# A change to a kernel

A Trainium2 kernel in Tile. Each change is traced through the code before it is run; then its result is given, and at the end why.

## The inputs

From the reference program:

~~~python
D_MODEL = 2048
BATCH = 1
SEQ = 256
DEPTH = 1
PLE_DIM = 256
D_CONV = D_MODEL // 2
CONV_K = 3
D_REC = D_MODEL // 2
HG_HEAD_DIM = 128
HG_HEADS = D_REC // HG_HEAD_DIM
HG_VDIM = D_REC // HG_HEADS
CHUNK = 64
EPS = 1e-6
LB_FLOOR = 1e-30
IN_SPLITS = [D_CONV, D_CONV, D_CONV, D_CONV,
             D_REC, D_REC, D_REC, D_REC,
             D_MODEL, D_MODEL]
IN_COLS = sum(IN_SPLITS)
kernel_name = "hybrid_shortconv_hgrn2_gated_merge"
_drawn_inputs = setup_inputs
def setup_inputs(seed: int = 0) -> dict:
    key = jax.random.key(seed)
    ks = jax.random.split(key, 16)
    f32 = jnp.float32
    nrm = lambda k, shp: jax.random.normal(k, shp, f32)
    return {
        "x": nrm(ks[0], (BATCH, SEQ, D_MODEL)),
        "p": nrm(ks[1], (DEPTH, BATCH, SEQ, PLE_DIM)),
        "norm_mix_g": 1.0 + 0.02 * nrm(ks[2], (DEPTH, D_MODEL)),
        "w_in": nrm(ks[3], (DEPTH, D_MODEL, IN_COLS)) * D_MODEL ** -0.5,
        "conv_w": nrm(ks[4], (DEPTH, CONV_K, D_CONV)) * CONV_K ** -0.5,
        "lb_param": 0.1 * nrm(ks[5], (DEPTH, D_REC)),
        "hg_norm_g": 1.0 + 0.02 * nrm(ks[6], (DEPTH, D_REC)),
        "w_a_out": nrm(ks[7], (DEPTH, D_CONV, D_MODEL)) * D_CONV ** -0.5,
        "w_b_out": nrm(ks[8], (DEPTH, D_REC, D_MODEL)) * D_REC ** -0.5,
        "w_o": nrm(ks[9], (DEPTH, D_MODEL, D_MODEL)) * D_MODEL ** -0.5,
        "ple_norm_g": 1.0 + 0.02 * nrm(ks[10], (DEPTH, D_MODEL)),
        "w_ple_gate": nrm(ks[11], (DEPTH, D_MODEL, D_MODEL)) * D_MODEL ** -0.5,
        "w_ple_proj": nrm(ks[12], (DEPTH, PLE_DIM, D_MODEL)) * PLE_DIM ** -0.5,
        "final_norm_g": 1.0 + 0.02 * nrm(ks[13], (D_MODEL,)),
    }
def setup_inputs(seed=0):
    import zlib
    import numpy as np
    out = dict(_drawn_inputs(seed))
    spreads = {}
    factors = {'norm_mix_g': 4.066,
     'hg_norm_g': 64.0,
     'ple_norm_g': 64.0,
     'final_norm_g': 7.689,
     'p': 8.0,
     'w_ple_gate': 8.0,
     'w_ple_proj': 8.0}
    for name, (base, spread) in spreads.items():
        noise = np.random.default_rng([zlib.crc32(name.encode()), seed]).standard_normal(out[name].shape)
        drawn = base * np.exp(spread * noise) if base else spread * noise
        out[name] = __import__('jax').numpy.asarray(drawn.astype(out[name].dtype))
    for name, factor in factors.items():
        out[name] = (out[name] * factor).astype(out[name].dtype)
    return out
~~~

## The kernel

This version passes the check below.

~~~python
from contextlib import ExitStack
import numpy as np
import concourse.bass as bass
import concourse.tile as tile
from concourse import mybir
from concourse._compat import with_exitstack
from concourse.masks import make_identity
F32 = mybir.dt.float32
F32R = mybir.dt.float32r
AF = mybir.ActivationFunctionType
ALU = mybir.AluOpType
PSUM = bass.MemoryType.PSUM
P = 128
T = 256
NT = T // P
D = 2048
KT = D // P
DC = 1024
DR = 1024
NH = 8
CW = 512
PLE = 256
EPS = 1e-6
LB_FLOOR = 1e-30
LB_MAX = 1.0 - 1e-6
SCAN = 64
LEVELS = [128, 64, 32, 16, 8, 4, 2]
_FIELD = {"c": 0, "b": 2, "xa": 4, "za": 6, "q": 8, "f": 10, "iv": 12, "og": 14, "ga": 16, "gb": 20}
IN_ORDER = [(n, j) for j in range(2) for n in ("f", "q", "iv", "og", "c", "xa", "za", "b")]
IN_ORDER += [(n, j) for j in range(4) for n in ("ga", "gb")]
PRM_GMIX, PRM_GPLE, PRM_GHG, PRM_LB, PRM_CONV = 0, 16, 32, 40, 48
PRM_N = 72
@with_exitstack
def hybrid_kernel(ctx, tc, xT, x, pT, prm, gfin, masks, w_in, w_a, w_b, w_o, w_pg, w_pp, out):
    nc = tc.nc
    const = ctx.enter_context(tc.tile_pool(name="const", bufs=1))
    wp = ctx.enter_context(tc.tile_pool(name="wp", bufs=1))
    small = ctx.enter_context(tc.tile_pool(name="small", bufs=1))
    ps = ctx.enter_context(tc.tile_pool(name="ps", bufs=1, space=PSUM))
    big = ctx.enter_context(tc.tile_pool(name="big", bufs=1))
    pools, closers = {}, {}
    def open_pool(name, side):
        closers[name] = ExitStack()
        pools[name] = closers[name].enter_context(
            tc.tile_pool(name=name, bufs=1, side=side, reuse_waits="tile")
        )
    def close_pool(name):
        closers.pop(name).close()
        del pools[name]
    open_pool("branch", "right")
    open_pool("tmp1", "right")
    state = {"tmp": "tmp1"}
    uid = [0]
    def nm(s):
        uid[0] += 1
        return f"{s}_{uid[0]}"
    def t4(tag="t4", bufs=None):
        bufs = bufs or {"tmp1": 9, "tmp2": 5, "tmp3": 5}[state["tmp"]]
        return pools[state["tmp"]].tile([P, 1024], F32, tag=tag, bufs=bufs, name=nm(tag))
    def bank(tag):
        return ps.tile([P, CW], F32, tag=tag, bufs=4, name=nm(tag))
    def sc(n, tag="sc", bufs=12):
        return small.tile([P, n], F32, tag=tag, bufs=bufs, name=nm(tag))
    class Weights:
        def __init__(self, dram):
            self.dram = dram
    stream = []
    loaded = {}
    parts = {}
    def load(pos):
        w, g, c = stream[pos]
        nch = w.shape[2]
        key = (id(w), g, c // 2)
        if key not in loaded:
            loaded[key] = wp.tile([P, 2, 2 * CW], F32, tag="raw", bufs=3, name=nm("raw"))
            if nch > 1 and pos >= 4:
                nc.sync.dma_start(out=loaded[key], in_=w[g, :, c : c + 2, :])
        if nch == 1 or pos < 4:
            nc.sync.dma_start(out=loaded[key][:, c % 2, :], in_=w[g, :, c, :])
        return loaded[key]
    def split(pos):
        w, g, c = stream[pos]
        src = load(pos)[:, c % 2, :]
        hi = wp.tile([P, 2 * CW], F32R, tag="whi", bufs=4, name=nm("whi"))
        lo = wp.tile([P, 2 * CW], F32R, tag="wlo", bufs=4, name=nm("wlo"))
        nc.scalar.activation(out=hi, in_=src, func=AF.Copy)
        nc.vector.tensor_tensor(out=lo, in0=src, in1=hi.bitcast(F32), op=ALU.subtract)
        parts[pos] = (hi, lo)
    prm_t = const.tile([P, PRM_N], F32, name="prm_t")
    nc.scalar.dma_start(out=prm_t, in_=prm)
    ident = const.tile([P, P], F32, name="ident")
    make_identity(nc, ident)
    mhalf = const.tile([P, 8], F32, name="mhalf")
    nc.gpsimd.memset(mhalf, -0.5)
    carry = const.tile([P, 1024], F32, name="carry")
    nc.gpsimd.memset(carry, 1.0)
    nc.gpsimd.memset(carry.rearrange("p (n c) -> p n c", c=SCAN)[:, :, 0:1], 0.0)
    mask_t = const.tile([P, len(LEVELS) + 1, P], mybir.dt.int32, name="mask_t")
    def gain(base, k):
        return prm_t[:, base + k : base + k + 1]
    def operand(pool, tag, n):
        return tuple(pool.tile([P, n, T], F32R, tag=tag + x, bufs=1, name=nm(tag + x)) for x in "hl")
    def put(op, k, src, scale=None):
        hi, lo = op[0][:, k, :], op[1][:, k, :]
        if scale is None:
            nc.scalar.activation(out=hi, in_=src, func=AF.Copy)
            nc.vector.tensor_tensor(out=lo, in0=src, in1=hi.bitcast(F32), op=ALU.subtract)
        else:
            nc.scalar.activation(out=hi, in_=src, func=AF.Identity, scale=scale)
            nc.vector.scalar_tensor_tensor(
                out=lo, in0=src, scalar=scale, in1=hi.bitcast(F32), op0=ALU.mult, op1=ALU.subtract
            )
    def rsqrt_of(ss, n, width, tag):
        v = sc(n, tag + "v", 2)
        nc.vector.tensor_scalar(
            out=v, in0=ss, scalar1=1.0 / width, scalar2=EPS, op0=ALU.mult, op1=ALU.add
        )
        r = sc(n, tag + "r", 2)
        nc.gpsimd.tensor_tensor(out=r, in0=v, in1=mhalf[:, :n], op=ALU.pow)
        return r
    def transposed(src, j_of, tag="s"):
        banks = []
        for half in range(2):
            b = bank(tag)
            for i in range(2):
                c = half * 2 + i
                for t in range(NT):
                    nc.tensor.transpose(
                        b[:, i * T + t * P : i * T + (t + 1) * P],
                        src[:, t * CW + c * P : t * CW + (c + 1) * P],
                        ident,
                    )
            banks.append(b)
        return banks
    def scaled(psum, dst):
        for t in range(NT):
            nc.scalar.activation(
                out=dst[:, t * CW : (t + 1) * CW], in_=psum[t], func=AF.Identity,
                scale=state["rstd1"][:, t : t + 1],
            )
    def sig(psum, dst):
        for t in range(NT):
            nc.scalar.activation(
                out=dst[:, t * CW : (t + 1) * CW], in_=psum[t], func=AF.Sigmoid,
                scale=state["rstd1"][:, t : t + 1],
            )
    def times(psum, other, dst):
        for t in range(NT):
            s = slice(t * CW, (t + 1) * CW)
            nc.vector.scalar_tensor_tensor(
                out=dst[:, s], in0=psum[t], scalar=state["rstd1"][:, t : t + 1], in1=other[:, s],
                op0=ALU.mult, op1=ALU.mult,
            )
    def ep_f(j, psum):
        fl = t4()
        scaled(psum, fl)
        yield
        bk = transposed(fl, None)
        yield
        sg, sn = t4(), t4()
        for h in range(2):
            s = slice(h * 512, (h + 1) * 512)
            nc.scalar.activation(out=sg[:, s], in_=bk[h], func=AF.Sigmoid)
            nc.scalar.activation(out=sn[:, s], in_=bk[h], func=AF.Sigmoid, scale=-1.0)
        yield
        kT = t4("kT", 1)
        for h in range(4):
            s = slice(h * T, (h + 1) * T)
            hd = j * 4 + h
            nc.vector.tensor_scalar(
                out=sg[:, s], in0=sg[:, s], scalar1=state["oml"][:, hd : hd + 1],
                scalar2=state["lbm"][:, hd : hd + 1], op0=ALU.mult, op1=ALU.add,
            )
            nc.vector.tensor_scalar(
                out=kT[:, s], in0=sn[:, s], scalar1=state["oml"][:, hd : hd + 1], scalar2=None,
                op0=ALU.mult,
            )
        yield
        lf = t4()
        nc.scalar.activation(out=lf, in_=sg, func=AF.Ln)
        yield
        b = t4("b", 1)
        nc.vector.tensor_tensor_scan(
            out=b, data0=carry, data1=lf, initial=0.0, op0=ALU.mult, op1=ALU.add
        )
        state["kT", j], state["b", j] = kT, b
    def ep_q(j, psum):
        sg, qt = t4(), t4()
        sig(psum, sg)
        times(psum, sg, qt)
        yield
        yield
        bk = transposed(qt, None)
        yield
        qT = t4("qT", 1)
        for h in range(2):
            nc.vector.tensor_copy(out=qT[:, h * 512 : (h + 1) * 512], in_=bk[h])
        state["qT", j] = qT
    def ep_iv(j, psum):
        v = t4("v", 1)
        scaled(psum, v)
        state["v", j] = v
        yield
    def ep_og(j, psum):
        sg, o = t4(), t4("og", 1)
        sig(psum, sg)
        times(psum, sg, o)
        state["og", j] = o
        yield
        yield
        yield from hgrn(j)
    def hgrn(j):
        kT, qT, b, v, og = (state[n, j] for n in ("kT", "qT", "b", "v", "og"))
        a = pools["tmp1"].tile([P, 2, 4, P], F32, tag="a", bufs=1, name=nm("a"))
        nc.gpsimd.memset(a, 0.0)
        aoff = pools["tmp1"].tile([P, 4, P], F32, tag="aoff", bufs=1, name=nm("aoff"))
        def products(lhs, rhs):
            bk = [bank("s") for _ in range(2)]
            for blk in range(2):
                for h in range(4):
                    s = slice(h * T + blk * P, h * T + (blk + 1) * P)
                    nc.tensor.matmul(
                        bk[blk][:, h * P : (h + 1) * P], lhs[:, s], rhs[:, s], start=True, stop=True
                    )
            return bk
        def keep(bk, lev):
            m = mask_t[:, lev : lev + 1, :].to_broadcast([P, 4, P])
            for blk in range(2):
                nc.vector.copy_predicated(
                    out=a[:, blk], mask=m, data=bk[blk].rearrange("p (h t) -> p h t", h=4)
                )
        def halves(ap, B):
            r = ap.rearrange("p (n two h) -> p n two h", two=2, h=B // 2)
            return r[:, :, 0, :], r[:, :, 1, :]
        def level(B, bb):
            n, h = 1024 // B, B // 2
            e, X = t4(), t4("X", 2)
            bl, br = halves(bb, B)
            el, er = halves(e, B)
            ref = bl[:, :, h - 1 : h].to_broadcast([P, n, h])
            if h > 1:
                nc.vector.tensor_tensor(out=el, in0=bl, in1=ref, op=ALU.subtract)
            else:
                nc.vector.memset(el, 0.0)
            if B > SCAN:
                src = br
            else:
                nc.gpsimd.tensor_tensor(out=er, in0=br, in1=ref, op=ALU.subtract)
                src = er
            nc.scalar.activation(out=el, in_=el, func=AF.Exp, scale=-1.0)
            nc.scalar.activation(out=er, in_=src, func=AF.Exp)
            xl, xr = halves(X, B)
            kl, _ = halves(kT, B)
            _, qr = halves(qT, B)
            nc.vector.tensor_tensor(out=xl, in0=el, in1=kl, op=ALU.mult)
            nc.gpsimd.tensor_tensor(out=xr, in0=er, in1=qr, op=ALU.mult)
            return X
        bk = products(kT, qT)
        yield
        yield
        keep(bk, len(LEVELS))
        X = level(LEVELS[0], b)
        yield
        yield
        for i in range(len(LEVELS)):
            nxt = level(LEVELS[i + 1], b) if i + 1 < len(LEVELS) else None
            bk = products(X, X)
            yield
            yield
            keep(bk, i)
            yield
            X = nxt
        b2 = t4()
        bv = b.rearrange("p (n two c) -> p n two c", two=2, c=SCAN)
        b2v = b2.rearrange("p (n two c) -> p n two c", two=2, c=SCAN)
        nc.gpsimd.tensor_copy(out=b2v[:, :, 0, :], in_=bv[:, :, 0, :])
        nc.vector.tensor_tensor(
            out=b2v[:, :, 1, :], in0=bv[:, :, 1, :],
            in1=bv[:, :, 0, SCAN - 1 : SCAN].to_broadcast([P, 8, SCAN]), op=ALU.add,
        )
        X = level(T, b2)
        yield
        yield
        bo = bank("s")
        for h in range(4):
            nc.tensor.matmul(
                bo[:, h * P : (h + 1) * P], X[:, h * T : h * T + P], X[:, h * T + P : (h + 1) * T],
                start=True, stop=True,
            )
        yield
        nc.vector.tensor_copy(out=aoff.rearrange("p h t -> p (h t)"), in_=bo)
        yield
        yield
        o = [bank("s") for _ in range(2)]
        for h in range(4):
            hs = slice(h * P, (h + 1) * P)
            nc.tensor.matmul(o[0][:, hs], a[:, 0, h, :], v[:, h * P : (h + 1) * P], start=True, stop=True)
            nc.tensor.matmul(o[1][:, hs], aoff[:, h, :], v[:, h * P : (h + 1) * P], start=True, stop=False)
            nc.tensor.matmul(
                o[1][:, hs], a[:, 1, h, :], v[:, CW + h * P : CW + (h + 1) * P], start=False, stop=True
            )
        yield
        osb, sq, yb = t4(), t4(), t4()
        ss = sc(8, "ssh", 2)
        for t in range(NT):
            s = slice(t * CW, (t + 1) * CW)
            nc.scalar.activation(out=osb[:, s], in_=o[t], func=AF.Copy)
        yield
        nc.gpsimd.tensor_tensor(out=sq, in0=osb, in1=osb, op=ALU.mult)
        yield
        nc.vector.tensor_reduce(
            out=ss, in_=sq.rearrange("p (n d) -> p n d", d=P), axis=mybir.AxisListType.X, op=ALU.add
        )
        rh = rsqrt_of(ss, 8, P, "rh")
        yield
        for n in range(8):
            s = slice(n * P, (n + 1) * P)
            nc.vector.scalar_tensor_tensor(
                out=yb[:, s], in0=osb[:, s], scalar=rh[:, n : n + 1], in1=og[:, s],
                op0=ALU.mult, op1=ALU.mult,
            )
        yield
        yield
        bk = transposed(yb, None)
        yield
        for h in range(2):
            for i in range(2):
                k = j * 4 + h * 2 + i
                put(state["ybT"], k, bk[h][:, i * T : (i + 1) * T], gain(PRM_GHG, k))
    def ep_c(j, psum):
        c = t4()
        scaled(psum, c)
        state["c", j] = c
        yield
    def ep_xa(j, psum):
        cx = t4()
        times(psum, state["c", j], cx)
        yield
        yield
        bk = transposed(cx, None)
        yield
        cv = t4("cv", 1)
        for h in range(2):
            for i in range(2):
                n = h * 2 + i
                k = j * 4 + n
                d, s = cv[:, n * T : (n + 1) * T], bk[h][:, i * T : (i + 1) * T]
                def w(tap):
                    c = PRM_CONV + tap * 8 + k
                    return prm_t[:, c : c + 1]
                nc.vector.tensor_scalar(out=d, in0=s, scalar1=w(2), scalar2=None, op0=ALU.mult)
                for back, tap in ((1, 1), (2, 0)):
                    nc.vector.scalar_tensor_tensor(
                        out=d[:, back:], in0=s[:, : T - back], scalar=w(tap), in1=d[:, back:],
                        op0=ALU.mult, op1=ALU.add,
                    )
            yield
        state["cv", j] = cv
    def ep_za(j, psum):
        sg, zs = t4(), t4()
        sig(psum, sg)
        times(psum, sg, zs)
        state["zs", j] = zs
        yield
    def ep_b(j, psum):
        bz = t4()
        times(psum, state["zs", j], bz)
        yield
        yield
        bk = transposed(bz, None)
        yield
        ya = t4()
        for h in range(2):
            s = slice(h * 512, (h + 1) * 512)
            nc.vector.tensor_tensor(out=ya[:, s], in0=state["cv", j][:, s], in1=bk[h], op=ALU.mult)
        yield
        hi, lo = (x[:, j * 4 : (j + 1) * 4, :].rearrange("p k t -> p (k t)") for x in state["yaT"])
        nc.scalar.activation(out=hi, in_=ya, func=AF.Copy)
        nc.vector.tensor_tensor(out=lo, in0=ya, in1=hi.bitcast(F32), op=ALU.subtract)
    def ep_ga(j, psum):
        g = t4("ga", 2)
        sig(psum, g)
        state["ga", j] = g
        yield
    def ep_gb(j, psum):
        g = t4("gb", 2)
        sig(psum, g)
        state["gb", j] = g
        yield
    def ep_a(j, psum):
        g = state["ga", j]
        for t in range(NT):
            s = slice(t * CW, (t + 1) * CW)
            nc.vector.tensor_tensor(out=g[:, s], in0=g[:, s], in1=psum[t], op=ALU.mult)
        yield
    def ep_bb(j, psum):
        ga, gb = state["ga", j], state["gb", j]
        for t in range(NT):
            s = slice(t * CW, (t + 1) * CW)
            nc.vector.tensor_tensor(out=gb[:, s], in0=gb[:, s], in1=psum[t], op=ALU.mult)
        nc.gpsimd.tensor_tensor(out=gb, in0=ga, in1=gb, op=ALU.add)
        yield
        yield
        bk = transposed(gb, None)
        yield
        for h in range(2):
            k = j * 4 + h * 2
            hi, lo = (x[:, k : k + 2, :].rearrange("p k t -> p (k t)") for x in state["mT"])
            nc.scalar.activation(out=hi, in_=bk[h], func=AF.Copy)
            nc.vector.tensor_tensor(out=lo, in0=bk[h], in1=hi.bitcast(F32), op=ALU.subtract)
    def ep_o(j, psum):
        xs = state["x"]
        src = t4()
        for t in range(NT):
            d = xs[:, t, j * CW : (j + 1) * CW]
            nc.vector.tensor_tensor(out=d, in0=d, in1=psum[t], op=ALU.add)
            nc.scalar.activation(
                out=src[:, t * CW : (t + 1) * CW], in_=d, func=AF.Square,
                accum_out=state["ss2"][:, t * 4 + j : t * 4 + j + 1],
            )
        yield
        bk = []
        for half in range(2):
            b = bank("s")
            for i in range(2):
                c = j * 4 + half * 2 + i
                for t in range(NT):
                    nc.tensor.transpose(
                        b[:, i * T + t * P : i * T + (t + 1) * P], xs[:, t, c * P : (c + 1) * P], ident
                    )
            bk.append(b)
        yield
        for h in range(2):
            for i in range(2):
                k = j * 4 + h * 2 + i
                put(state["x1T"], k, bk[h][:, i * T : (i + 1) * T], gain(PRM_GPLE, k))
        if j == 3:
            tot = sc(2, "tot2", 1)
            nc.vector.tensor_reduce(
                out=tot, in_=state["ss2"].rearrange("p (t j) -> p t j", t=NT),
                axis=mybir.AxisListType.X, op=ALU.add,
            )
            state["rstd2"] = rsqrt_of(tot, NT, D, "r2")
    def ep_pp(j, psum):
        pw = t4("pw", 2)
        for t in range(NT):
            nc.scalar.activation(out=pw[:, t * CW : (t + 1) * CW], in_=psum[t], func=AF.Copy)
        state["pw", j] = pw
        yield
    def ep_pg(j, psum):
        xs, pw, gt = state["x"], state["pw", j], t4()
        junk = t4()
        for t in range(NT):
            s = slice(t * CW, (t + 1) * CW)
            d = xs[:, t, j * CW : (j + 1) * CW]
            nc.scalar.activation(
                out=gt[:, s], in_=psum[t], func=AF.Sigmoid, scale=state["rstd2"][:, t : t + 1]
            )
            nc.vector.tensor_tensor(out=gt[:, s], in0=gt[:, s], in1=pw[:, s], op=ALU.mult)
            nc.vector.tensor_tensor(out=d, in0=d, in1=gt[:, s], op=ALU.add)
            nc.scalar.activation(
                out=junk[:, s], in_=d, func=AF.Square,
                accum_out=state["ss3"][:, t * 4 + j : t * 4 + j + 1],
            )
        yield
        for t in range(NT):
            d = xs[:, t, j * CW : (j + 1) * CW]
            eng = nc.vector if j == 3 else nc.gpsimd
            eng.tensor_tensor(out=d, in0=d, in1=state["gfin"][:, j * CW : (j + 1) * CW], op=ALU.mult)
        if j == 3:
            tot = sc(2, "tot3", 1)
            nc.vector.tensor_reduce(
                out=tot, in_=state["ss3"].rearrange("p (t j) -> p t j", t=NT),
                axis=mybir.AxisListType.X, op=ALU.add,
            )
            r = rsqrt_of(tot, NT, D, "r3")
            for t in range(NT):
                for h in range(2):
                    d = xs[:, t, h * 1024 : (h + 1) * 1024]
                    if h == 0:
                        nc.scalar.activation(out=d, in_=d, func=AF.Identity, scale=r[:, t : t + 1])
                    else:
                        nc.vector.tensor_scalar(
                            out=d, in0=d, scalar1=r[:, t : t + 1], scalar2=None, op0=ALU.mult
                        )
                    nc.sync.dma_start(out=out[:, t, h * 1024 : (h + 1) * 1024], in_=d)
    epilogues = {
        "f": ep_f, "q": ep_q, "iv": ep_iv, "og": ep_og, "c": ep_c, "xa": ep_xa, "za": ep_za, "b": ep_b,
        "ga": ep_ga, "gb": ep_gb, "A": ep_a, "B": ep_bb, "O": ep_o, "PG": ep_pg, "PP": ep_pp,
    }
    groups = []
    for n, (kind, j) in enumerate(IN_ORDER):
        groups.append((kind, j, w_in, n, "hT"))
        if kind == "gb":
            groups.append(("A", j, w_a, j, "yaT"))
            groups.append(("B", j, w_b, j, "ybT"))
    groups += [("O", j, w_o, j, "mT") for j in range(4)]
    for j in range(4):
        groups.append(("PP", j, w_pp, j, "pT"))
        groups.append(("PG", j, w_pg, j, "x1T"))
    steps = []
    for gi, (kind, j, w, g, op) in enumerate(groups):
        for c in range(w.shape[2]):
            stream.append((w, g, c))
            steps.append((gi, c))
    state["hT"] = operand(big, "x", KT)
    LEAD = 3
    xraw = []
    for i in range(4):
        r = t4()
        for n in range(2):
            k = 4 * i + 2 * n
            nc.scalar.dma_start(
                out=r.rearrange("p (k t) -> p k t", k=4)[:, 2 * n : 2 * n + 2, :], in_=xT[:, k : k + 2, :]
            )
        xraw.append(r)
    def put_x(i):
        for n in range(2):
            k = 2 * i + n
            put(state["hT"], k, xraw[k // 4][:, (k % 4) * T : (k % 4 + 1) * T], gain(PRM_GMIX, k))
    def begin():
        part = sc(4, "ss1", 1)
        for t in range(NT):
            for h in range(2):
                xs = t4()
                nc.sync.dma_start(out=xs, in_=x[:, t, h * 1024 : (h + 1) * 1024])
                n = 2 * t + h
                nc.scalar.activation(
                    out=xs, in_=xs, func=AF.Square, accum_out=part[:, n : n + 1]
                )
        ss = sc(2, "ss1s", 1)
        nc.vector.tensor_reduce(
            out=ss, in_=part.rearrange("p (t h) -> p t h", t=NT), axis=mybir.AxisListType.X, op=ALU.add
        )
        state["rstd1"] = rsqrt_of(ss, NT, D, "r1")
        nc.sync.dma_start(out=mask_t, in_=masks)
        lb = prm_t[:, PRM_LB : PRM_LB + NH]
        sh, ex, rc, sm, lba = (sc(NH, f"lb{i}", 1) for i in range(5))
        nc.vector.tensor_tensor(out=sh, in0=lb, in1=lb, op=ALU.subtract)
        nc.scalar.activation(out=ex, in_=sh, func=AF.Exp)
        nc.vector.reciprocal(out=rc, in_=ex)
        nc.vector.tensor_tensor(out=sm, in0=ex, in1=rc, op=ALU.mult)
        nc.vector.tensor_tensor(out=lba, in0=sm, in1=sm, op=ALU.subtract)
        lbc, lbm, oml = (sc(NH, f"lc{i}", 1) for i in range(3))
        nc.vector.tensor_scalar(
            out=lbc, in0=lba, scalar1=0.0, scalar2=LB_MAX, op0=ALU.max, op1=ALU.min
        )
        nc.vector.tensor_scalar(out=lbm, in0=lbc, scalar1=LB_FLOOR, scalar2=None, op0=ALU.max)
        nc.vector.tensor_scalar(
            out=oml, in0=lbc, scalar1=-1.0, scalar2=1.0, op0=ALU.mult, op1=ALU.add
        )
        state["lbm"], state["oml"] = lbm, oml
    def second_part():
        close_pool("tmp1")
        open_pool("m", "left")
        open_pool("tmp2", "right")
        state["tmp"] = "tmp2"
        state["mT"] = operand(pools["m"], "m", KT)
    def third_part():
        close_pool("tmp2")
        close_pool("branch")
        open_pool("tmp3", "right")
        state["tmp"] = "tmp3"
        xs = pools["tmp3"].tile([P, NT, D], F32, name="xs")
        for t in range(NT):
            nc.sync.dma_start(out=xs[:, t, :], in_=x[:, t, :])
        state["x"] = xs
        g = pools["tmp3"].tile([P, D], F32, name="gfin_t")
        nc.sync.dma_start(out=g, in_=gfin.partition_broadcast(P))
        state["gfin"] = g
        pr = t4()[:, : 2 * T]
        nc.sync.dma_start(out=pr.rearrange("p (k t) -> p k t", k=2), in_=pT)
        state["pT"] = operand(pools["tmp3"], "p", 2)
        hi, lo = (v.rearrange("p k t -> p (k t)") for v in state["pT"])
        nc.scalar.activation(out=hi, in_=pr, func=AF.Copy)
        nc.vector.tensor_tensor(out=lo, in0=pr, in1=hi.bitcast(F32), op=ALU.subtract)
        state["ss2"] = sc(8, "ss2", 1)
        state["ss3"] = sc(8, "ss3", 1)
    def advance():
        for e in list(active):
            try:
                next(e)
            except StopIteration:
                active.remove(e)
    def finish():
        n = 0
        while active:
            advance()
            n += 1
        if n:
            print("late epilogues:", n)
    active = []
    psum = None
    for pos, (gi, c) in enumerate(steps):
        kind, j, w, g, opname = groups[gi]
        if pos == 0:
            for q in range(LEAD):
                put_x(q)
                split(q)
        if pos + LEAD < len(steps):
            if pos + LEAD < 8:
                put_x(pos + LEAD)
            split(pos + LEAD)
        if pos == 5:
            begin()
        if c == 0:
            psum = [bank("g") for _ in range(NT)]
        hi, lo = parts.pop(pos)
        oh, ol = state[opname]
        nch = w.shape[2]
        for i in range(2):
            k = 2 * c + i
            wh, wl = hi[:, i * CW : (i + 1) * CW], lo[:, i * CW : (i + 1) * CW]
            first, last = k == 0, k == 2 * nch - 1
            for t in range(NT):
                ts = slice(t * P, (t + 1) * P)
                nc.tensor.matmul(psum[t], oh[:, k, ts], wh, start=first, stop=False)
                nc.tensor.matmul(psum[t], oh[:, k, ts], wl, start=False, stop=False)
                nc.tensor.matmul(psum[t], ol[:, k, ts], wh, start=False, stop=last)
        advance()
        if kind == "O" and j == 0 and c == nch - 3:
            finish()
            third_part()
        if c == nch - 1:
            if kind == "f" and j == 0:
                for n in ("yaT", "ybT"):
                    state[n] = operand(pools["branch"], n, DC // P)
            if kind == "ga" and j == 0:
                finish()
                second_part()
            if kind == "O" and j == 0:
                state["x1T"] = operand(big, "x", KT)
            active.append(epilogues[kind](j, psum))
            try:
                next(active[-1])
            except StopIteration:
                active.pop()
    finish()
    close_pool("tmp3")
    close_pool("m")
def _chunks(w):
    k, n = w.shape
    v = w.reshape(k // 256, 2, P, n // CW, CW)
    return np.ascontiguousarray(v.transpose(3, 2, 0, 1, 4)).reshape(n // CW, P, k // 256, 2 * CW)
def _features(v):
    return v.reshape(-1, P).T
def _level_masks():
    s, t = np.meshgrid(np.arange(P), np.arange(P), indexing="ij")
    m = [(s // B == t // B) & (s % B < B // 2) & (t % B >= B // 2) for B in LEVELS] + [s == t]
    return np.ascontiguousarray(np.stack(m, 1).astype(np.int32))
def kernel(**inputs):
    import concourse.bacc as bacc
    from concourse.bass_utils import run_bass_kernel_spmd
    a = {k: np.asarray(v) for k, v in inputs.items()}
    x2 = a["x"].reshape(T, D)
    w_in = a["w_in"].reshape(D, -1)
    cols = np.concatenate([np.arange((_FIELD[n] + j) * CW, (_FIELD[n] + j + 1) * CW) for n, j in IN_ORDER])
    prm = np.concatenate(
        [
            _features(a["norm_mix_g"].reshape(-1)),
            _features(a["ple_norm_g"].reshape(-1)),
            _features(a["hg_norm_g"].reshape(-1)),
            _features(a["lb_param"].reshape(-1)),
            _features(a["conv_w"].reshape(-1)),
        ],
        1,
    )
    arrays = {
        "xT": np.ascontiguousarray(x2.reshape(T, KT, P).transpose(2, 1, 0)),
        "x": np.ascontiguousarray(x2.reshape(NT, P, D).transpose(1, 0, 2)),
        "pT": np.ascontiguousarray(a["p"].reshape(T, PLE // P, P).transpose(2, 1, 0)),
        "prm": np.ascontiguousarray(prm),
        "gfin": np.ascontiguousarray(a["final_norm_g"].reshape(D)),
        "masks": _level_masks(),
        "w_in": _chunks(w_in[:, cols]),
        "w_a": _chunks(a["w_a_out"].reshape(DC, D)),
        "w_b": _chunks(a["w_b_out"].reshape(DR, D)),
        "w_o": _chunks(a["w_o"].reshape(D, D)),
        "w_pg": _chunks(a["w_ple_gate"].reshape(D, D)),
        "w_pp": _chunks(a["w_ple_proj"].reshape(PLE, D)),
    }
    nc = bacc.Bacc("TRN2", target_bir_lowering=False, num_devices=1)
    args = [
        nc.dram_tensor(f"in_{n}", v.shape, mybir.dt.from_np(v.dtype), kind="ExternalInput").ap()
        for n, v in arrays.items()
    ]
    out = nc.dram_tensor("out_0", (P, NT, D), F32, kind="ExternalOutput").ap()
    with tile.TileContext(nc) as tc:
        hybrid_kernel(tc, *args, out)
    r = run_bass_kernel_spmd(nc, [{f"in_{n}": v for n, v in arrays.items()}], core_ids=[0])
    got = r.results[0]["out_0"]
    return np.ascontiguousarray(got.transpose(1, 0, 2)).reshape(1, T, D)
~~~

## The check

Each version is built for the chip and then run in the instruction-level simulator with its race detector on. The run must end, and the outputs must be finite and agree with the reference within bounds. A version can fail by a data race, a semaphore race, a deadlock, NaN or inf, wrong values, a read of memory that it has not written, or a refusal by the build. The simulator fills memory that was never written with NaN and refuses most reads of bytes that still belong to an earlier tile. Tile gives a tile its slot at its first write; tiles of one tag take their slots in the order in which the code first writes them, while other ready work may be reordered; a deadlock over slots is found when the kernel is built.

## Change 1, to the kernel above

~~~diff
--- before.py
+++ after.py
@@ -24,7 +24,7 @@
 LB_FLOOR = 1e-30
 LB_MAX = 1.0 - 1e-6
 SCAN = 64
-LEVELS = [128, 64, 32, 16, 8, 4, 2]
+LEVELS = [128, 64, 32, 16, 8, 4]
 _FIELD = {"c": 0, "b": 2, "xa": 4, "za": 6, "q": 8, "f": 10, "iv": 12, "og": 14, "ga": 16, "gb": 20}
 IN_ORDER = [(n, j) for j in range(2) for n in ("f", "q", "iv", "og", "c", "xa", "za", "b")]
 IN_ORDER += [(n, j) for j in range(4) for n in ("ga", "gb")]
@@ -55,7 +55,7 @@
         uid[0] += 1
         return f"{s}_{uid[0]}"
     def t4(tag="t4", bufs=None):
-        bufs = bufs or {"tmp1": 9, "tmp2": 5, "tmp3": 5}[state["tmp"]]
+        bufs = bufs or {"tmp1": 8, "tmp2": 5, "tmp3": 5}[state["tmp"]]
         return pools[state["tmp"]].tile([P, 1024], F32, tag=tag, bufs=bufs, name=nm(tag))
     def bank(tag):
         return ps.tile([P, CW], F32, tag=tag, bufs=4, name=nm(tag))
@@ -95,7 +95,7 @@
     carry = const.tile([P, 1024], F32, name="carry")
     nc.gpsimd.memset(carry, 1.0)
     nc.gpsimd.memset(carry.rearrange("p (n c) -> p n c", c=SCAN)[:, :, 0:1], 0.0)
-    mask_t = const.tile([P, len(LEVELS) + 1, P], mybir.dt.int32, name="mask_t")
+    mask_t = const.tile([P, len(LEVELS) + 4, P], mybir.dt.int32, name="mask_t")
     def gain(base, k):
         return prm_t[:, base + k : base + k + 1]
     def operand(pool, tag, n):
@@ -151,6 +151,8 @@
                 out=dst[:, s], in0=psum[t], scalar=state["rstd1"][:, t : t + 1], in1=other[:, s],
                 op0=ALU.mult, op1=ALU.mult,
             )
+    def segments(ap):
+        return ap.rearrange("p (h k s c) -> p h k s c", h=4, k=2, c=SCAN)
     def ep_f(j, psum):
         fl = t4()
         scaled(psum, fl)
@@ -176,14 +178,28 @@
                 op0=ALU.mult,
             )
         yield
-        lf = t4()
-        nc.scalar.activation(out=lf, in_=sg, func=AF.Ln)
-        yield
-        b = t4("b", 1)
+        lf, last = t4(), sc(8, "lfl", 2)
+        lv, fv = segments(lf), segments(sg)
+        nc.gpsimd.memset(lv[:, :, 1, :, 0:1], 0.0)
+        nc.scalar.activation(out=lv[:, :, 0], in_=fv[:, :, 0], func=AF.Ln)
+        nc.scalar.activation(
+            out=lv[:, :, 1, :, 1:], in_=fv[:, :, 1, :, : SCAN - 1], func=AF.Ln
+        )
+        nc.scalar.activation(
+            out=last.rearrange("p (h s) -> p h s", h=4), in_=fv[:, :, 1, :, SCAN - 1], func=AF.Ln
+        )
+        yield
+        b, tot = t4("b", 1), sc(16, "tot", 2)
         nc.vector.tensor_tensor_scan(
             out=b, data0=carry, data1=lf, initial=0.0, op0=ALU.mult, op1=ALU.add
         )
-        state["kT", j], state["b", j] = kT, b
+        bv, tv = segments(b), tot.rearrange("p (h k s) -> p h k s", h=4, k=2)
+        nc.vector.tensor_copy(out=tv[:, :, 0], in_=bv[:, :, 0, :, SCAN - 1])
+        nc.vector.tensor_tensor(
+            out=tv[:, :, 1], in0=bv[:, :, 1, :, SCAN - 1],
+            in1=last.rearrange("p (h s) -> p h s", h=4), op=ALU.add,
+        )
+        state["kT", j], state["b", j], state["tot", j] = kT, b, tot
     def ep_q(j, psum):
         sg, qt = t4(), t4()
         sig(psum, sg)
@@ -210,86 +226,118 @@
         yield
         yield from hgrn(j)
     def hgrn(j):
-        kT, qT, b, v, og = (state[n, j] for n in ("kT", "qT", "b", "v", "og"))
-        a = pools["tmp1"].tile([P, 2, 4, P], F32, tag="a", bufs=1, name=nm("a"))
+        kT, qT, b, tot, v, og = (state[n, j] for n in ("kT", "qT", "b", "tot", "v", "og"))
+        tmp = pools["tmp1"]
+        a = tmp.tile([P, 2, 4, P], F32, tag="a", bufs=1, name=nm("a"))
         nc.gpsimd.memset(a, 0.0)
-        aoff = pools["tmp1"].tile([P, 4, P], F32, tag="aoff", bufs=1, name=nm("aoff"))
-        def products(lhs, rhs):
-            bk = [bank("s") for _ in range(2)]
-            for blk in range(2):
-                for h in range(4):
-                    s = slice(h * T + blk * P, h * T + (blk + 1) * P)
-                    nc.tensor.matmul(
-                        bk[blk][:, h * P : (h + 1) * P], lhs[:, s], rhs[:, s], start=True, stop=True
-                    )
+        both = tmp.tile([P, 4, P], F32, tag="both", bufs=1, name=nm("both"))
+        aoff = tmp.tile([P, 4, P], F32, tag="aoff", bufs=1, name=nm("aoff"))
+        def products(X):
+            bk = bank("s")
+            for h in range(4):
+                s = slice(h * P, (h + 1) * P)
+                nc.tensor.matmul(bk[:, s], X[:, 0, h, :], X[:, 1, h, :], start=True, stop=True)
             return bk
-        def keep(bk, lev):
-            m = mask_t[:, lev : lev + 1, :].to_broadcast([P, 4, P])
-            for blk in range(2):
-                nc.vector.copy_predicated(
-                    out=a[:, blk], mask=m, data=bk[blk].rearrange("p (h t) -> p h t", h=4)
-                )
+        def keep(dst, mask, src):
+            nc.vector.copy_predicated(
+                out=dst, mask=mask_t[:, mask : mask + 1, :].to_broadcast([P, 4, P]), data=src
+            )
+        def heads(ap):
+            return ap.rearrange("p (h t) -> p h t", h=4)
         def halves(ap, B):
             r = ap.rearrange("p (n two h) -> p n two h", two=2, h=B // 2)
             return r[:, :, 0, :], r[:, :, 1, :]
-        def level(B, bb):
+        def tiles(ap, B):
+            return ap.rearrange("p (h k n two c) -> p h k n two c", h=4, k=2, two=2, c=B // 2)
+        def combine(e, B):
+            X = t4("X", 2).rearrange("p (w h t) -> p w h t", w=2, h=4)
+            ev, kv, qv = tiles(e, B), tiles(kT, B), tiles(qT, B)
+            xv = X.rearrange("p w h (n two c) -> p w h n two c", two=2, c=B // 2)
+            for w, blk, half, src, eng in (
+                (0, 0, 0, kv, nc.vector), (0, 1, 1, kv, nc.gpsimd),
+                (1, 1, 0, qv, nc.vector), (1, 0, 1, qv, nc.gpsimd),
+            ):
+                eng.tensor_tensor(
+                    out=xv[:, w, :, :, half, :], in0=ev[:, :, blk, :, half, :], in1=src[:, :, blk, :, half, :],
+                    op=ALU.mult,
+                )
+            return X
+        def level(B):
             n, h = 1024 // B, B // 2
-            e, X = t4(), t4("X", 2)
-            bl, br = halves(bb, B)
+            e = t4()
+            bl, br = halves(b, B)
             el, er = halves(e, B)
-            ref = bl[:, :, h - 1 : h].to_broadcast([P, n, h])
-            if h > 1:
+            if B > SCAN:
+                nc.scalar.activation(out=el, in_=halves(y, B)[0], func=AF.Exp, scale=-1.0)
+                nc.scalar.activation(out=er, in_=br, func=AF.Exp)
+            else:
+                ref = bl[:, :, h - 1 : h].to_broadcast([P, n, h])
                 nc.vector.tensor_tensor(out=el, in0=bl, in1=ref, op=ALU.subtract)
-            else:
-                nc.vector.memset(el, 0.0)
-            if B > SCAN:
-                src = br
-            else:
                 nc.gpsimd.tensor_tensor(out=er, in0=br, in1=ref, op=ALU.subtract)
-                src = er
-            nc.scalar.activation(out=el, in_=el, func=AF.Exp, scale=-1.0)
-            nc.scalar.activation(out=er, in_=src, func=AF.Exp)
-            xl, xr = halves(X, B)
-            kl, _ = halves(kT, B)
-            _, qr = halves(qT, B)
-            nc.vector.tensor_tensor(out=xl, in0=el, in1=kl, op=ALU.mult)
-            nc.gpsimd.tensor_tensor(out=xr, in0=er, in1=qr, op=ALU.mult)
-            return X
-        bk = products(kT, qT)
-        yield
-        yield
-        keep(bk, len(LEVELS))
-        X = level(LEVELS[0], b)
+                nc.scalar.activation(out=el, in_=el, func=AF.Exp, scale=-1.0)
+                nc.scalar.activation(out=er, in_=er, func=AF.Exp)
+            return combine(e, B)
+        y = t4("y", 1)
+        nc.vector.tensor_tensor(
+            out=y.rearrange("p (n c) -> p n c", c=SCAN), in0=b.rearrange("p (n c) -> p n c", c=SCAN),
+            in1=tot.rearrange("p (n o) -> p n o", o=1).to_broadcast([P, 16, SCAN]), op=ALU.subtract,
+        )
+        yield
+        X = level(LEVELS[0])
         yield
         yield
         for i in range(len(LEVELS)):
-            nxt = level(LEVELS[i + 1], b) if i + 1 < len(LEVELS) else None
-            bk = products(X, X)
+            nxt = level(LEVELS[i + 1]) if i + 1 < len(LEVELS) else None
+            bk = products(X)
             yield
             yield
-            keep(bk, i)
+            keep(both, i, heads(bk))
             yield
             X = nxt
-        b2 = t4()
-        bv = b.rearrange("p (n two c) -> p n two c", two=2, c=SCAN)
-        b2v = b2.rearrange("p (n two c) -> p n two c", two=2, c=SCAN)
-        nc.gpsimd.tensor_copy(out=b2v[:, :, 0, :], in_=bv[:, :, 0, :])
+        e = t4()
+        el, er = halves(e, P)
+        yl, yr = halves(y, P)
         nc.vector.tensor_tensor(
-            out=b2v[:, :, 1, :], in0=bv[:, :, 1, :],
-            in1=bv[:, :, 0, SCAN - 1 : SCAN].to_broadcast([P, 8, SCAN]), op=ALU.add,
-        )
-        X = level(T, b2)
-        yield
-        yield
-        bo = bank("s")
-        for h in range(4):
-            nc.tensor.matmul(
-                bo[:, h * P : (h + 1) * P], X[:, h * T : h * T + P], X[:, h * T + P : (h + 1) * T],
-                start=True, stop=True,
-            )
+            out=el, in0=yl,
+            in1=tot.rearrange("p (n s) -> p n s", s=2)[:, :, 1:2].to_broadcast([P, 8, SCAN]), op=ALU.subtract,
+        )
+        nc.scalar.activation(out=el, in_=el, func=AF.Exp, scale=-1.0)
+        nc.scalar.activation(out=er, in_=yr, func=AF.Exp, scale=-1.0)
+        X = t4("X", 2).rearrange("p (w h t) -> p w h t", w=2, h=4)
+        ev, kv, qv = (z.rearrange("p (h k t) -> p h k t", h=4, k=2) for z in (e, kT, qT))
+        nc.vector.tensor_tensor(out=X[:, 0], in0=ev[:, :, 0], in1=kv[:, :, 0], op=ALU.mult)
+        nc.gpsimd.tensor_tensor(out=X[:, 1], in0=ev[:, :, 1], in1=qv[:, :, 1], op=ALU.mult)
+        f, rf = (t4()[:, :512] for _ in range(2))
+        bl, br = halves(b, 2)
+        nc.vector.tensor_tensor(
+            out=f.rearrange("p (n c) -> p n c", c=1), in0=br, in1=bl, op=ALU.subtract
+        )
+        nc.scalar.activation(out=f, in_=f, func=AF.Exp)
+        nc.vector.reciprocal(out=rf, in_=f)
+        yield
+        yield
+        bo = products(X)
+        k2, q2 = tiles(kT, 2), tiles(qT, 2)
+        fv, rv = (z.rearrange("p (h k n) -> p h k n", h=4, k=2) for z in (f, rf))
+        for blk in range(2):
+            kk, qq = k2[:, :, blk, :, 1 - blk, 0], q2[:, :, blk, :, 1 - blk, 0]
+            nc.vector.tensor_tensor(out=kk, in0=kk, in1=rv[:, :, blk], op=ALU.mult)
+            nc.gpsimd.tensor_tensor(out=qq, in0=qq, in1=fv[:, :, blk], op=ALU.mult)
+            keep(a[:, blk], len(LEVELS) + blk, both)
         yield
         nc.vector.tensor_copy(out=aoff.rearrange("p h t -> p (h t)"), in_=bo)
         yield
+        bk = [bank("s") for _ in range(2)]
+        for blk in range(2):
+            for h in range(4):
+                s = slice(h * T + blk * P, h * T + (blk + 1) * P)
+                nc.tensor.matmul(
+                    bk[blk][:, h * P : (h + 1) * P], kT[:, s], qT[:, s], start=True, stop=True
+                )
+        yield
+        yield
+        for blk in range(2):
+            keep(a[:, blk], len(LEVELS) + 2 + blk, heads(bk[blk]))
         yield
         o = [bank("s") for _ in range(2)]
         for h in range(4):
@@ -349,9 +397,12 @@
                     c = PRM_CONV + tap * 8 + k
                     return prm_t[:, c : c + 1]
                 nc.vector.tensor_scalar(out=d, in0=s, scalar1=w(2), scalar2=None, op0=ALU.mult)
-                for back, tap in ((1, 1), (2, 0)):
+                for tap, to, fr, n_ in (
+                    (1, 1, 0, P - 1), (1, P, P + 1, P - 1), (1, T - 1, P - 1, 1),
+                    (0, 2, 0, P - 2), (0, P, P + 2, P - 2), (0, T - 2, P - 1, 1), (0, T - 1, P - 2, 1),
+                ):
                     nc.vector.scalar_tensor_tensor(
-                        out=d[:, back:], in0=s[:, : T - back], scalar=w(tap), in1=d[:, back:],
+                        out=d[:, to : to + n_], in0=s[:, fr : fr + n_], scalar=w(tap), in1=d[:, to : to + n_],
                         op0=ALU.mult, op1=ALU.add,
                     )
             yield
@@ -646,13 +697,17 @@
     return v.reshape(-1, P).T
 def _level_masks():
     s, t = np.meshgrid(np.arange(P), np.arange(P), indexing="ij")
-    m = [(s // B == t // B) & (s % B < B // 2) & (t % B >= B // 2) for B in LEVELS] + [s == t]
+    levels = [(s // B == t // B) & (s % B // (B // 2) != t % B // (B // 2)) for B in LEVELS]
+    rest = s // 2 == t // 2
+    m = levels + [(s < t) & ~rest, (s > t) & ~rest, (s <= t) & rest, (s >= t) & rest]
     return np.ascontiguousarray(np.stack(m, 1).astype(np.int32))
+def _in_order(v):
+    return np.concatenate([v[:P], v[: P - 1 : -1]], 0)
 def kernel(**inputs):
     import concourse.bacc as bacc
     from concourse.bass_utils import run_bass_kernel_spmd
     a = {k: np.asarray(v) for k, v in inputs.items()}
-    x2 = a["x"].reshape(T, D)
+    x2, p2 = _in_order(a["x"].reshape(T, D)), _in_order(a["p"].reshape(T, PLE))
     w_in = a["w_in"].reshape(D, -1)
     cols = np.concatenate([np.arange((_FIELD[n] + j) * CW, (_FIELD[n] + j + 1) * CW) for n, j in IN_ORDER])
     prm = np.concatenate(
@@ -668,7 +723,7 @@
     arrays = {
         "xT": np.ascontiguousarray(x2.reshape(T, KT, P).transpose(2, 1, 0)),
         "x": np.ascontiguousarray(x2.reshape(NT, P, D).transpose(1, 0, 2)),
-        "pT": np.ascontiguousarray(a["p"].reshape(T, PLE // P, P).transpose(2, 1, 0)),
+        "pT": np.ascontiguousarray(p2.reshape(T, PLE // P, P).transpose(2, 1, 0)),
         "prm": np.ascontiguousarray(prm),
         "gfin": np.ascontiguousarray(a["final_norm_g"].reshape(D)),
         "masks": _level_masks(),
@@ -689,4 +744,4 @@
         hybrid_kernel(tc, *args, out)
     r = run_bass_kernel_spmd(nc, [{f"in_{n}": v for n, v in arrays.items()}], core_ids=[0])
     got = r.results[0]["out_0"]
-    return np.ascontiguousarray(got.transpose(1, 0, 2)).reshape(1, T, D)
+    return _in_order(got.transpose(1, 0, 2).reshape(T, D)).reshape(1, T, D)
~~~

### Trace

1. Hunks in order.
- `LEVELS` loses 2; `t4` in tmp1 gets 8 slots; `mask_t` gets 10 rows.
- `segments`; `ep_f` shifts the logs of block 1 and adds `last`, `tot` (pool small).
- `hgrn`: new tiles `both`, `y`, `f`, `rf`; one "s" bank per level; `kT`, `qT` rescaled in place; four new masks.
- `ep_xa`: seven conv slices per chunk.
- Host: `_level_masks`; `_in_order` on x, p and the output.

2. Order. `v[: P - 1 : -1]` is rows 255..128, so position 128+i holds time 255−i. The map is its own inverse, which makes the output call right.

3. Conv. Tap 1: (1,0,127) is forward in block 0. (128,129,127): position p takes p+1, one step earlier in time, p=128..254. (255,127,1): time 128 takes time 127. Tap 0: (128,130,126) covers 128..253. Position 254 (time 129) takes 127, position 255 (time 128) takes 126. All causal, all slices inside 256 columns.

4. Scan. Block 1: the memset writes c=0, the Ln writes c=1..63 from `fv` c=0..62, and block 0 is written whole, so `lf` has no unwritten byte. `b` in block 1 is the exclusive prefix b[c] = Σ lf[<c]. `tot` for block 1 adds `last` = lf[63], the full segment sum; index (h,k,s) matches the 16 segments of `y = b − tot`.

5. Levels, B ≤ 64. `combine` gives X[0] = (block-0 k left, block-1 k right) and X[1] = (block-1 q left, block-0 q right).
- s left, t right is block 0: exp(ref−b_s)·exp(b_t−ref), the forward decay.
- s right, t left is block 1: key at the higher position, hence earlier. The factor is exp(b_s−b_t) = Σ over positions t..s−1, which is times (key, query]. Correct.
- All exponents are ≤ 0.

B=128: `el` = exp(tot−b), `er` = exp(b_right). Block 0: Σ(s+1..63)+Σ(64..t). Block 1: query left Σ(t..63), key right Σ(64..s−1). Both are right.

6. Masks. Levels 128..4 cover every pair with s//2≠t//2, each once. `both` has no memset: does `keep(a[:, blk], len(LEVELS) + blk, both)` read unwritten bytes? The entries with s//2==t//2 are never selected by masks 0..5, and masks 6 and 7 carry `& ~rest`, so none of them is copied into `a`. The operand still spans them. If an unselected element of a predicated output does not count as written, this is a read of unwritten memory; `a` is zeroed first, `both` is not. The Trainium skill does not say how a predicated write is accounted. The question stays open as a possibility only.

7. Off-diagonal block. Key block 0: left exp(tot0+tot1−b), right exp(tot1−b), correct. Query block 1, left positions (later times): exp(−(b−tot_s0−tot_s1)) = Σ(t..63)+tot_s1. Right: Σ(t..127). Together these span times 128..query. Correct, with exponents ≤ 0.

8. The pair level. `f = exp(br − bl)`, with index n of 512 = (h,k,64).
- Block 0: b[odd]−b[even] = lf[odd], the gate of the odd position.
- Block 1: lf[even], the gate of the even position.
- `1 - blk` picks odd in block 0 and even in block 1: the later token of each pair. Its k is multiplied by `rf`=1/f, its q by f.
- Off-diagonal: k_early·q_late·f. Diagonal: (k/f)·(q·f) = k·q.
Algebraically right. Masks 8 and 9 keep these entries. The in-place writes come after all reads of the old `kT`, `qT` in trace order, and Tile tracks those dependencies.

9. Range of `rf`. With one layer, `sh = lb − lb` = 0, `sm` = 1, `lba` = 0, so `lbm` = 1e-30, `oml` = 1, and the gate is max-floored sigmoid + 1e-30. The logit is (x·rstd·g)·w with g ≈ 4.066 and w of variance 1/2048, so its spread is about 4.07. Over 256×1024 draws the extreme is near 4.7σ ≈ −19, so f ≥ about 5e-9 and `rf` ≤ about 2e8. Even a sigmoid that returns 0 gives f = 1e-30 and `rf` = 1e30, finite in fp32. q·f is about 1e-9 or larger in the usual case, far from underflow. The relative error of (k·rf)(q·f) is a few ulp, whatever the error in f, since `rf` is taken from the same f. The unselected products reach about 2e8·|q|·128, finite. No inf or NaN arises here.

10. Slots of "t4", now 8 in tmp1. Start: the last of the four `xraw` is held until `put_x(7)` at pos 4; `begin` at pos 5 takes four `xs` in turn, each freed at once. In `hgrn(0)`: `e` per level is short-lived; the tail holds `e`, `f`, `rf`, then `osb`, `sq`, `yb`.
- Timing: `ep_og(0)` starts at pos 31. Yields: 2, then 1+2, then 18, so the tail block runs at about pos 54. `products` at 56, `o` at about 61, `osb` 62, `yb` 65, transposes 67, `put` 68.
- Alongside: `c` from pos 39 to 47, `cx` 47–49, `sg`/`zs` at 55 (`zs` to 63), `bz` 63, `ya` 66–67, `fl` 71.
- Peak near 55–56: `f`, `rf`, `e`, `sg`, `zs` = 5. Near 63–66: `osb`, `sq`, `yb`, `zs`, `bz`, `ya` ≤ 6. Under 8.

11. Single-slot tags. `kT`(1) is written at about pos 74, `b`(1) at 76, `qT`(1) at 82. The last reads by `hgrn(0)` are at about 58. `cv`(1) comes far later. `y`, `both`, `a`, `aoff` are reused only at pos 97 and after. "X" with 2 slots: `nxt` is written while X is live; the slot it needs belonged to the X whose `products` came in the previous trip. No cycle.

12. Banks "s", 4 slots. Levels hold one bank. `ep_xa` holds two at 49–51: three in all. `bo` 56–57, `bk` pair 58–60, `o` pair 61–62, `ep_b` pair 65–66, `hgrn` pair 67–68. At most four. Each group of matmuls is started and stopped in its own columns before the next start in its bank, so a later start clears bits but not data.

13. SBUF. tmp1 before: 9×4 + six single tags ×4 + X 8 + a 4 + aoff 2 = 74 KiB. After: 32 + 24 + y 4 + 8 + 4 + 2 + both 2 = 76 KiB. `mask_t` grows from 4 to 5 KiB. Others: wp 24+16+16 = 56, big 32, branch 32, const about 10, small about 1. Total about 207 KiB against roughly 208.
In bytes: 77824 + 57344 + 32768 + 32768 = 200704. const: carry 4096, mask 5120, ident 512, prm 288, mhalf 32 = 10048. small: sc-tags at 32 B each, ss1, ss1s, r1v/r1r 4, lb 5, lc 3, ssh 2, rh 4, tot2, r2 4, tot3, r3 4, ss2, ss3 = 32 slots, 1024 B; lfl 64, tot 128: 1216. Sum 211968 against about 212,800, leaving roughly 800 B. It fits narrowly if padding is 32 B.

14. Operand legality. `xv[:, w, :, :, half, :]` has three free dims (h,n,c). `lv[:, :, 1, :, 1:]` has three. GpSimd touches SBUF only. Mask and data of the SBUF `keep` both start at partition 0, so there is no quadrant mismatch.

15. Weighing. Indices, decays, ranges, slots and banks close. No fault is certain. Two risks remain: the read of `both` over never-selected entries, and the narrow SBUF margin. The riskiest access is `keep(a[:, blk], len(LEVELS) + blk, both)`; `& ~rest` keeps those entries out of `a`. The forecast is a pass, with an unwritten read as the likeliest alternative.

Verdict before the run: it passes the check (chance of passing: 57 in 100).

### Result

The version read memory that it had not written, or went out of bounds.

~~~text
RuntimeError: Attempt to read data for sbuf tensor both_149_850 (id: 145) accessed memory that's partially uninitialized
~~~

## Trying a fix

Step 6 found this fault but left it open: the message's `both_149_850` is the `both` tile of `hgrn`. The never-selected `s//2 == t//2` entries remain unwritten, and the access spans them. `both` needs a whole-tile write before its first `keep`, as `a` has.

~~~diff
--- before.py
+++ after.py
@@ -232,4 +232,5 @@
         nc.gpsimd.memset(a, 0.0)
         both = tmp.tile([P, 4, P], F32, tag="both", bufs=1, name=nm("both"))
+        nc.gpsimd.memset(both, 0.0)
         aoff = tmp.tile([P, 4, P], F32, tag="aoff", bufs=1, name=nm("aoff"))
         def products(X):
~~~

The memset writes every byte of `both` before any `keep` touches it, and masks 6 and 7 still leave the zeros out of `a`. No tile or byte is added. In `hgrn(1)` the memset waits for the last reads of `both` in `hgrn(0)`, which come earlier, so no cycle arises. What remains is a fault that the stop hid, such as wrong values after the pair rescale; the index algebra speaks against it. Chance of passing: 88 in 100.

The patched version passed the check.

The run confirms that the zeroed `both` satisfies the check and that the outputs stay within bounds; the patched version was not run on a chip. Masks 6 and 7 still keep the zeros out of `a`, so the patch quiets the check and the selected values are the same as before. It keeps the whole change and costs one GpSimd instruction per `hgrn`, with waits around it.

## Why change 1 failed

The simulator refused a read of `both` while part of it was unwritten, and only `keep` uses that tile; the message does not say which `keep` it stopped at, nor whether that one took `both` as `data` or as its destination. Before the change, `nc.gpsimd.memset(a, 0.0)` covered the destination, and `data` was always a PSUM bank filled by four matmuls. By masks 6 and 7, stale bytes would not reach the output on a chip (not run).

The trace in hindsight. Step 6 had the evidence: "The operand still spans them" and "`a` is zeroed first, `both` is not". It then ended with "The question stays open as a possibility only." Step 15 still listed it as a risk, but forecast a pass on "`& ~rest` keeps those entries out of `a`". That line settles the values copied, not whether the bytes are read. The forecast of a pass needs a checker that counts the unselected elements as written or exempts them from the read, and the check as printed grants neither.

The printed code pointed the other way. The check lists a read of unwritten memory as a failure, the holes in `both` exist on every schedule, and the earlier kernel never gave `copy_predicated` a partly written tile. That should have made the unwritten read the forecast and not the alternative.

The sum of 211968 bytes in step 13 holds on recount. The second risk, the SBUF margin, was no fault: the failing version built, and the patched version allocates the same tiles and passed.

To carry over. When a new tile is filled only by `copy_predicated` and later passed whole as an operand, take the union of the writing masks. If it leaves holes and no other write covers them first, expect the simulator to refuse that `data` read even if the reader's mask skips those holes.
